# Mixer block: spatial gating, memory attention, state-space branch, gated feed-forward, final norm

A Trainium2 kernel in raw Bass, and a series of changes to it. Each change is traced through the code, then its result is given.

The kernel streams 136 weight tiles from DRAM through two `raw` slots: the sync engine loads a tile, the scalar engine rounds it into `w_hi`, Pool subtracts to get `w_lo` (`last_hi` and `last_lo` for the last tile), and the tensor engine forms three products of high and low parts per operand pair. Semaphores count each stage (`raw_loaded`, one per slot, and `w_rounded`, `w_ready`, `w_used`), and every engine waits for the count that belongs to its tile. Each engine runs its own program, with `Fori` loops for the repeated rounds, and only the semaphores order one engine against another. Buffers stand at fixed offsets, and a region serves several in turn: the bytes at `o_h` first hold `h_hi` and `h_lo`, and at the end `osq`, `osum`, `spread`, `last_hi` and `last_lo`. The last two weight tiles are multiplied in two token halves, so that the final norm of one half overlaps the products of the other.

## The inputs

The reference program's inputs, by name, type and shape:

~~~text
x: float32 [1, 512, 1024]
mem: float32 [1, 256, 1024]
g_mix: float32 [1, 1024]
w_in: float32 [1, 1024, 5120]
b_gate: float32 [1, 3072]
a_re: float32 [1, 32, 64]
a_im: float32 [1, 32, 64]
log_dt: float32 [1, 32]
bm_re: float32 [1, 32, 64, 16]
bm_im: float32 [1, 32, 64, 16]
cm_re: float32 [1, 32, 16, 64]
cm_im: float32 [1, 32, 16, 64]
d_skip: float32 [1, 512]
w_glu: float32 [1, 512, 512]
b_glu: float32 [1, 512]
g_sgu: float32 [1, 512]
beta_sgu: float32 [1, 512]
w_s: float32 [1, 4, 128, 128]
b_s: float32 [1, 4, 128]
g_mem: float32 [1, 1024]
w_kv: float32 [1, 1024, 1024]
w_a_out: float32 [1, 512, 1024]
w_b_out: float32 [1, 512, 1024]
w_c_out: float32 [1, 512, 1024]
w_out: float32 [1, 1024, 1024]
g_ffn: float32 [1, 1024]
w_gate: float32 [1, 1024, 2816]
w_up: float32 [1, 1024, 2816]
w_down: float32 [1, 2816, 1024]
g_final: float32 [1024]
~~~

## The kernel

This version passes the check below. Parts that the changes do not touch are left out, as marked.

~~~python
from contextlib import ExitStack
import concourse.bass as bass
import numpy as np
from concourse import mybir
P = 128
D = 1024
T = 512
M = 256
KD = D // P
WB = 512
KB = WB // P
FF = 2816
KF = FF // P
HEADS = 4
EPS = 1e-6
SCALE = 128.0 ** -0.5
TILE = 1024
BLOCKS = 16
ROUND = 4
ROUNDS = BLOCKS // ROUND
L = 4
NC = T // L
CH = 32
T_ZA, T_ZV = 0, 4
T_QK = 8
T_VU = 16
T_J1 = 24
T_J2 = T_J1 + 6 * 4
T_GLU = T_J2 + 2
T_WO = T_J2 + 14
T_FF = T_WO + KD
T_DN = T_FF + 4 * (KF // 2)
TILES = T_DN + KF
WARM_UP = 24
RAW = 2
NS = 2
C_GMIX, C_GMEM, C_GFFN, C_GFIN = 0, 8, 16, 24
C_BGATE = 32
C_BGLU = C_BGATE + 24
C_ID = C_BGLU + 4
C_ARE = C_ID + P
C_AIM, C_LDT = C_ARE + 16, C_ARE + 32
PADDED = BLOCKS + ROUND
C_BRE = C_ARE + 48
C_BIM = C_BRE + 16 * PADDED
C_CRE = C_BIM + 16 * PADDED
C_CIM = C_CRE + 256
C_D = C_CIM + 256
N_SMALL = C_D + 16
TWO_PI = 2 * np.pi
ROUNDER = 12582912.0
PI_HI = 6.28125
PI_MID = float(np.float32(round((TWO_PI - PI_HI) * 2 ** 20) / 2 ** 20))
PI_LO = float(np.float32(TWO_PI - PI_HI - PI_MID))
HALF_PI = float(np.float32(np.pi / 2))
SIN_MAX = 3.1415925
def build(nc, xt_d, mem_d, small_d, sgu_d, w_d, out_d):
    F = mybir.dt.float32
    R = mybir.dt.float32r
    ACT = mybir.ActivationFunctionType
    ALU = mybir.AluOpType
    AX = mybir.AxisListType.X
    ds = bass.ds
    with ExitStack() as ctx:
        def sem(name):
            return ctx.enter_context(nc.semaphore(name))
        base = (nc.sbuf_base + 63) // 64 * 64
        def at(name, off, shape, dt=F):
            return nc.alloc_sbuf_tensor_at(name, shape, dt, offset=off)
# ... lines 70 to 80 left out
        o_g = o_f + 8192
        o_s = o_g + 6144
        o_d = o_s + (N_SMALL * 4 + 63) // 64 * 64
        raw = at("raw", o_raw, [P, RAW, TILE])
        w_hi = at("w_hi", o_hi, [P, NS, TILE], R)
        w_lo = at("w_lo", o_lo, [P, NS, TILE], R)
        xT = at("xT", o_x, [P, KD, T])
        h_hi = at("h_hi", o_h, [P, KD, T], R)
        h_lo = at("h_lo", o_h + 16384, [P, KD, T], R)
        osq = at("osq", o_h, [P, KD, T])
        osum = at("osum", o_h + 16384, [P, 2, T])
        spread = at("spread", o_h + 20480, [P, 4, P])
        last_hi = at("last_hi", o_h + 22528, [P, TILE], R)
        last_lo = at("last_lo", o_h + 26624, [P, TILE], R)
        memf = at("memf", o_a, [P, KD, M])
        qT = at("qT", o_a, [P, HEADS, T])
        kT = at("kT", o_a + 8192, [P, HEADS, M])
        vM = at("vM", o_a + 12288, [P, 2, WB])
        mgf = at("mgf", o_a, [P, KD, T])
        vtok = at("vtok", o_b, [P, 4, WB])
        ug = at("ug", o_b + 8192, [P, KB, T])
        sgu = at("sgu", o_b + 16384, [P, 4, WB])
        prob = at("prob", o_b + 24576, [P, 8, M])
        bb_tmp = at("bb_tmp", o_b + 24576, [P, 4, BLOCKS, 16])
        ba = [at(f"ba{i}", o_b + 2048 * i, [P, ROUND, L, CH]) for i in range(2)]
# ... lines 106 to 156 left out
        bank = [ctx.enter_context(nc.psum_tensor(f"bank{i}", [P, T], F)) for i in range(8)]
        ident = small[:, C_ID:C_ID + P]
        def fv(t):
            return t.bitcast(F)
        def flat(ap):
            return ap.rearrange("p a b -> p (a b)")
        def sems(names):
            return [sem(n) for n in names.split()]
        raw_loaded = [sem(f"raw_loaded{i}") for i in range(RAW)]
        w_rounded, w_ready, w_half = sems("w_rounded w_ready w_half")
        w_used = sem("w_used")
        x_loaded = [sem(f"x_loaded{i}") for i in range(4)]
        vec_loaded, small_loaded, mem_loaded, sgu_loaded = sems("vec_loaded small_loaded mem_loaded sgu_loaded")
        consts, wst_masked = sems("consts wst_masked")
        dve_step = sem("dve_step")
        norms = {n: dict(zip(("sq", "sum", "ssq", "std", "hi", "lo"),
                             sems(" ".join(f"{n}_{k}" for k in ("sq", "sum", "ssq", "std", "hi", "lo")))))
                 for n in ("x", "m", "f")}
        tok_ssq, tok_std, rstd_ready, mrstd_ready = sems("tok_ssq tok_std rstd_ready mrstd_ready")
        za_taken, zv_taken, zq_taken, k_taken, v_taken, zu_scaled, zu_ready = sems(
            "za_taken zv_taken zq_taken k_taken v_taken zu_scaled zu_ready")
        var_ready, vstd_ready, vln_ready = sems("var_ready vstd_ready vln_ready")
        sgu_done, sgu_taken, yb_f, yb_hi_s, yb_lo_s = sems("sgu_done sgu_taken yb_f yb_hi_s yb_lo_s")
        sc_done, mx_ready, exp_done, p_ready = sems("sc_done mx_ready exp_done p_ready")
        pt_done, pt_act, pt_dve, pv_done, o_hi_s, o_lo_s = sems("pt_done pt_act pt_dve pv_done o_hi_s o_lo_s")
# ... lines 182 to 194 left out
        OUT_DVE, OUT_POOL = range(0, 6), range(6, KD)
        HALF = T // 2
        HALVES = (slice(0, HALF), slice(HALF, T))
        def before(eng, *sems):
            for x in sems:
                eng.drain().then_inc(x, 1)
        SCORE_BANK, PT_BANK = (0, 2, 0, 0), (2, 2, 0, 2)
        SGU_BANK = (6, 7, 0, 1)
        J2_TILE = [T_J2 + t for t in (0, 1, 4, 5, 8, 9, 10, 11)]
        J2_OUT = [T_J2 + t for t in (6, 7, 12, 13)]
        WIDE_BANKS = ((1, 2), (3, 4))
        Y_BANK, G_BANK = (2, 3, 6, 7), (0, 1, 4, 5)
        class Steps:
            def __init__(self, eng, s):
                self.eng, self.s, self.base, self.n = eng, s, 0, 0
            def go(self, ins):
                ins.then_inc(self.s, 1)
                self.n += 1
            def wait(self):
                self.eng.wait_ge(self.s, self.base + self.n)
            def link(self, ins):
                self.go(ins)
                self.wait()
            def enter(self, i, per):
                self.outer, self.per = self.base + self.n, per
                self.base, self.n = self.base + self.n + i * per, 0
            def leave(self, count):
                assert self.n == self.per, self.n
                self.base, self.n = self.outer + count * self.per, 0
        block = ctx.enter_context(nc.Block())
        @block.sync
        def _(sp):
            def load_weights(s, t, tile):
                sp.dma_start(raw[:, s, :], tile).then_inc(raw_loaded[s], 16)
            def load_x(i):
                sp.dma_start(xT[:, 2 * i:2 * i + 2, :], xt_d[:, 2 * i:2 * i + 2, :]).then_inc(x_loaded[i], 16)
            sp.dma_start(small[:, 0:C_ARE], small_d[:, 0:C_ARE]).then_inc(vec_loaded, 16)
            load_x(0)
            load_weights(0, 0, w_d[0, :, :])
            load_x(1)
            load_x(2)
            load_x(3)
            load_weights(1, 1, w_d[1, :, :])
            def next_weights(t):
                sp.wait_ge(w_ready, t + 1 - RAW)
                load_weights(t % RAW, t, w_d[t, :, :])
            next_weights(2)
            sp.dma_start(memf[:, :, :], mem_d).then_inc(mem_loaded, 16)
            next_weights(3)
            sp.dma_start(small[:, C_ARE:N_SMALL], small_d[:, C_ARE:N_SMALL]).then_inc(small_loaded, 16)
            next_weights(4)
            sp.dma_start(sgu[:, :, :], sgu_d).then_inc(sgu_loaded, 16)
            next_weights(5)
            with nc.sync.Fori(3, TILES // RAW) as i:
                for s in range(RAW):
                    sp.wait_ge(w_ready, i * RAW + (s + 1 - RAW))
                    load_weights(s, i * RAW + s, w_d[ds(i * RAW + s, 1), :, :].rearrange("a p n -> p (a n)"))
            for h, tokens in enumerate(HALVES):
                for k in (0, 1, 6, 2, 3, 7, 4, 5):
                    if k in OUT_DVE:
                        sp.wait_ge(out_dve, len(OUT_DVE) * h + k + 1)
                    else:
                        sp.wait_ge(out_pool, len(OUT_POOL) * h + k - OUT_POOL[0] + 1)
                    sp.dma_start(out_d[k, :, tokens], xT[:, k, tokens]).then_inc(out_stored, 16)
            sp.wait_ge(out_stored, 2 * 16 * KD)
        @block.gpsimd
        def _(pool):
            nc.gpsimd.memset(ones[:, :], 1.0)
            nc.gpsimd.memset(eps[:, :], EPS).then_inc(consts, 1)
            def low_weights(s, t):
                pool.wait_ge(w_rounded, t + 1)
                nc.gpsimd.tensor_tensor(w_lo[:, s, :], raw[:, s, :], fv(w_hi[:, s, :]),
                                        ALU.subtract).then_inc(w_ready, 1)
            def low_weights_in_halves(s, t):
                pool.wait_ge(w_rounded, t + 1)
                for j, done in enumerate((w_half, w_ready)):
                    c = slice(j * TILE // 2, (j + 1) * TILE // 2)
                    nc.gpsimd.tensor_tensor(w_lo[:, s, c], raw[:, s, c], fv(w_hi[:, s, c]),
                                            ALU.subtract).then_inc(done, 1)
            for t in range(NS):
                low_weights_in_halves(t, t)
            with nc.gpsimd.Fori(1, T_QK // NS) as i:
                for s in range(NS):
                    low_weights(s, i * NS + s)
            pool.wait_ge(sgu_loaded, 16)
            wst = sgu[:, 3, :].rearrange("p (g t) -> p g t", g=4)
            nc.gpsimd.affine_select(out=wst, in_=wst, pattern=[[0, 4], [1, P]], compare_op=ALU.is_ge,
                                    fill=0.0, base=0, channel_multiplier=-1).then_inc(wst_masked, 1)
            with nc.gpsimd.Fori(T_QK // NS, T_J1 // NS) as i:
                for s in range(NS):
                    low_weights_in_halves(s, i * NS + s)
            with nc.gpsimd.Fori(T_J1 // NS, TILES // NS - 1) as i:
                for s in range(NS):
                    low_weights(s, i * NS + s)
            low_weights(0, TILES - 2)
            pool.wait_ge(w_rounded, TILES)
            nc.gpsimd.tensor_tensor(last_lo[:, :], raw[:, 1, :], fv(last_hi[:, :]), ALU.subtract).then_inc(w_ready, 1)
            def sum_odd(h, tokens):
                pool.wait_ge(x2_sq, KD * h + 4)
                nc.gpsimd.tensor_tensor(osum[:, 1, tokens], osq[:, 1, tokens], osq[:, 3, tokens], ALU.add
                                        ).then_inc(sum_pool, 1)
                pool.wait_ge(x2_sq, KD * h + 6)
                pool.wait_ge(sum_pool, 2 * h + 1)
                nc.gpsimd.tensor_tensor(osum[:, 1, tokens], osum[:, 1, tokens], osq[:, 5, tokens], ALU.add
                                        ).then_inc(sum_pool, 1)
            def scale_out(h, tokens):
                pool.wait_ge(o_rstd, h + 1)
                for k in OUT_POOL:
                    pool.wait_ge(xg_ready, len(OUT_POOL) * h + k - OUT_POOL[0] + 1)
                    nc.gpsimd.tensor_tensor(xT[:, k, tokens], xT[:, k, tokens], rstd[:, tokens], ALU.mult
                                            ).then_inc(out_pool, 1)
            for step in (sum_odd, scale_out):
                for h, tokens in enumerate(HALVES):
                    step(h, tokens)
        @block.scalar
        def _(act):
            def round_weights(t, m=0, per=0):
                slot = t % NS
                act.wait_ge(raw_loaded[slot], 16 * (per // 2) * m + 16 * (t // 2 + 1))
                if t >= NS:
                    act.wait_ge(w_used, per * m + (t + 1 - NS))
                nc.scalar.activation(w_hi[:, slot, :], raw[:, slot, :], ACT.Copy).then_inc(w_rounded, 1)
            def square(s, src, k, width):
                if k >= 2:
                    act.wait_ge(s["sum"], k - 1)
                nc.scalar.activation(sq[:, k % 2, 0:width], src, ACT.Square).then_inc(s["sq"], 1)
            def root(out, src):
                return nc.scalar.activation(out, src, ACT.Sqrt, bias=eps[:, 0:1], scale=1.0 / D)
            def round_tile(s, dst, src, gain, k):
                nc.scalar.activation(dst[:, k, :], src[:, k, :], ACT.Copy,
                                     scale=small[:, gain + k:gain + k + 1]).then_inc(s["hi"], 1)
            act.wait_ge(consts, 1)
            nc.scalar.activation(tstd[:, 0:1], ones[:, 0:1], ACT.Copy)
            act.wait_ge(vec_loaded, 16)
            for k in range(KD):
                if k % 2 == 0:
# ... lines 331 to 334 left out
            for k in range(KD):
                square(norms["x"], xT[:, k, :], k, T)
                if k == 3:
                    round_weights(T_ZA + 2)
            act.wait_ge(mem_loaded, 16)
            for k in range(KD):
                round_tile(norms["m"], m_hi, memf, C_GMEM, k)
# ... lines 342 to 348 left out
            act.wait_ge(tok_ssq, 1)
            root(tstd[:, :], bank[6][:, 0:4]).then_inc(tok_std, 1)
            round_weights(T_ZV)
            act.wait_ge(norms["m"]["ssq"], 1)
# ... lines 353 to 355 left out
            round_weights(T_ZV + 1)
            act.wait_ge(small_loaded, 16)
            nc.scalar.activation(s5p[:, 0, 0:16], small[:, C_LDT:C_LDT + 16], ACT.Exp).then_inc(dt_ready, 1)
            round_weights(T_ZV + 2)
# ... lines 360 to 368 left out
            for c in range(4):
                nc.scalar.activation(vtok[:, c, :], bank[4 + c][:, :], ACT.Gelu_apprx_tanh,
                                     scale=trstd[:, c:c + 1]).then_inc(zv_taken, 1)
            for t in range(2, 6):
                round_weights(T_QK + t)
            act.wait_ge(var_ready, 4)
            nc.scalar.activation(vstd[:, :], mv[:, :, 1], ACT.Sqrt, bias=eps[:, 0:1]).then_inc(vstd_ready, 1)
            for t in range(6, 10):
                round_weights(T_QK + t)
# ... lines 378 to 387 left out
            def gelu_u(c):
                act.wait_ge(zu_scaled, c + 1)
                nc.scalar.activation(ug[:, c, :], ug[:, c, :], ACT.Gelu_apprx_tanh).then_inc(zu_ready, 1)
            def take_pt(h):
                act.wait_ge(pt_done, h + 1)
                if h >= 2:
                    act.wait_ge(pv_done, h - 1)
                nc.scalar.activation(pT[:, h % 2, 0, :], bank[PT_BANK[h]][:, :], ACT.Copy).then_inc(pt_act, 1)
            def round_o(h):
                act.wait_ge(pv_done, h + 1)
                nc.scalar.activation(o_hiT[:, h, :], bank[4 + h % 2][:, :], ACT.Copy).then_inc(o_hi_s, 1)
            def round_yb(g):
                act.wait_ge(yb_f, g + 1)
                nc.scalar.activation(yb_hi[:, g, :], ug[:, g, :], ACT.Copy).then_inc(yb_hi_s, 1)
            softmax_exp(0)
            softmax_exp(1)
# ... lines 404 to 429 left out
            act.wait_ge(y_taken, 1)
            def half_tanh(buf, src, bias):
                return nc.scalar.activation(buf, src, ACT.Tanh, bias=bias, scale=0.5)
            def gate(n, m, done, col):
                act.wait_ge(j1_g, 4 * m + (done + 1))
                half_tanh(th[:, n, :], th[:, n, :], hbias[:, ds(2 * m + (col + n), 1)]).then_inc(j1_th, 1)
            with nc.scalar.Fori(0, ROUNDS) as m:
                for n in range(2):
# ... lines 438 to 460 left out
            for c in range(KB):
                nc.scalar.activation(ya_hi[:, c, :], yaf[:, c, :], ACT.Copy).then_inc(ya_hi_s, 1)
            def gate0(g):
                act.wait_ge(j2_g, g + 1)
                half_tanh(zg[:, g % 4, :], zg[:, g % 4, :], hbias[:, g:g + 1]).then_inc(j2_th, 1)
            def round_merged(g):
                act.wait_ge(j2_m, g + 1)
                nc.scalar.activation(mg_hi[:, g, :], mf[:, g % 2, :], ACT.Copy).then_inc(j2_hi, 1)
            for n in range(2):
                round_weights(T_J2 + 2 + n)
                gate0(n)
            for t in range(2):
                round_weights(T_J2 + 4 + t)
                act.wait_ge(w_used, T_GLU + t + 1)
                for c in (2 * t, 2 * t + 1):
                    if c >= 2:
                        act.wait_ge(y2_f, c - 1)
                    half_tanh(th[:, c % 2, :], bank[Y_BANK[c]][:, :], hbias[:, 24 + c:25 + c]).then_inc(glu_th, 1)
                for c in (2 * t, 2 * t + 1):
                    act.wait_ge(y2_f, c + 1)
                    nc.scalar.activation(y2_hi[:, c, :], y2f[:, c % 2, :], ACT.Copy).then_inc(y2_hi_s, 1)
            for n in range(2):
                round_weights(T_J2 + 6 + n)
# ... lines 484 to 506 left out
                def round_hidden(n):
                    act.wait_ge(ff_act, 2 * i + (n + 1))
                    nc.scalar.activation(act_hi[:, ds(2 * i + n, 1), :], actf[:, n:n + 1, :], ACT.Copy
                                         ).then_inc(ff_hi, 1)
                round_weights(T_FF + 3, i, 4)
                round_weights(T_FF + 4, i, 4)
                for n in range(2):
                    act.wait_ge(ff_g, 2 * i + (n + 2))
                    nc.scalar.activation(silu[:, n, :], silu[:, n, :], ACT.Silu).then_inc(ff_silu, 1)
                round_hidden(0)
                round_weights(T_FF + 5, i, 4)
                round_hidden(1)
                round_weights(T_FF + 6, i, 4)
            with nc.scalar.Fori(0, KF // 2 - 2) as i:
                for j in range(2):
                    round_weights(T_DN + 3 + j, i, 2)
            act.wait_ge(raw_loaded[1], 16 * (TILES // 2))
            nc.scalar.activation(last_hi[:, :], raw[:, 1, :], ACT.Copy).then_inc(w_rounded, 1)
            def square_x2(h, k):
                act.wait_ge(x2_ready, KD * h + k + 1)
                nc.scalar.activation(osq[:, k, HALVES[h]], xT[:, k, HALVES[h]], ACT.Square).then_inc(x2_sq, 1)
            def times_gain(h):
                for k in OUT_POOL:
                    act.wait_ge(x2_sq, KD * h + k + 1)
                    nc.scalar.activation(xT[:, k, HALVES[h]], xT[:, k, HALVES[h]], ACT.Copy,
                                         scale=small[:, C_GFIN + k:C_GFIN + k + 1]).then_inc(xg_ready, 1)
            def last_root(h):
                act.wait_ge(o_ssq, h + 1)
                root(tstd[:, 2 * h:2 * h + 2], bank[0][:, 0:2]).then_inc(o_std, 1)
            def take_wide(h):
                act.wait_ge(o_wide, 2 * h + 2)
                nc.scalar.activation(rstd[:, HALVES[h]], bank[WIDE_BANKS[h][1]][:, 0:HALF], ACT.Copy
                                     ).then_inc(o_rstd, 1)
            for k in range(KD):
                square_x2(0, k)
            times_gain(0)
            for k in range(KD):
                square_x2(1, k)
                if k == 3:
                    last_root(0)
            times_gain(1)
            take_wide(0)
            last_root(1)
            take_wide(1)
        @block.vector
        def _(dve):
            V = nc.vector
            steps = Steps(dve, dve_step)
            go, link = steps.go, steps.link
            def tt(out, a, b, op):
                return V.tensor_tensor(out, a, b, op)
            def add_square(s, k, width, value):
                dve.wait_ge(s["sq"], value)
                if k == 0:
                    V.tensor_copy(sqsum[:, 0:width], sq[:, 0, 0:width]).then_inc(s["sum"], 1)
                else:
                    dve.wait_ge(s["sum"], k)
                    tt(sqsum[:, 0:width], sqsum[:, 0:width], sq[:, k % 2, 0:width], ALU.add).then_inc(s["sum"], 1)
            def low_tile(s, hi, lo, src, gain, k):
                dve.wait_ge(s["hi"], k + 1)
                V.scalar_tensor_tensor(lo[:, k, :], src[:, k, :], small[:, gain + k:gain + k + 1], fv(hi[:, k, :]),
                                       ALU.mult, ALU.subtract).then_inc(s["lo"], 1)
            dve.wait_ge(vec_loaded, 16)
            for k in range(KD):
                if k % 2 == 0:
                    dve.wait_ge(x_loaded[k // 2], 16)
                low_tile(norms["x"], h_hi, h_lo, xT, C_GMIX, k)
            for k in range(KD):
                add_square(norms["x"], k, T, k + 1)
            dve.wait_ge(mem_loaded, 16)
            for k in range(KD):
                low_tile(norms["m"], m_hi, m_lo, memf, C_GMEM, k)
# ... lines 579 to 584 left out
            dve.wait_ge(tok_std, 1)
            V.reciprocal(trstd[:, :], tstd[:, :]).then_inc(rstd_ready, 1)
            for c in range(3):
                dve.wait_ge(w_used, T_ZA + c + 1)
# ... lines 589 to 597 left out
            are, aim = small[:, C_ARE:C_ARE + 16], small[:, C_AIM:C_AIM + 16]
            dve.wait_ge(small_loaded, 16)
            go(V.memset(s5p[:, 8:10, BLOCKS:PADDED], 0.0))
            dve.wait_ge(dt_ready, 1)
# ... lines 602 to 631 left out
            def wide(v, n):
                return v.unsqueeze(2).to_broadcast([P, BLOCKS, n])
# ... lines 634 to 646 left out
            def turn_squared(re, im, rs, is_):
                go(tt(T0, rs, rs, ALU.mult))
                go(tt(T1, is_, is_, ALU.mult))
                go(V.scalar_tensor_tensor(T2, rs, 2.0, is_, ALU.mult, ALU.mult))
                steps.wait()
                go(tt(re, T0, T1, ALU.subtract))
                link(V.tensor_copy(im, T2))
# ... lines 654 to 675 left out
            link(V.reciprocal(vrs[:, :], vstd[:, :]))
            dve.wait_ge(sgu_loaded, 16)
            for c in range(4):
                link(V.tensor_scalar(vtok[:, c, :], vtok[:, c, :], mv[:, c, 0:1], vrs[:, c:c + 1],
# ... lines 680 to 697 left out
            def head_scale(h):
                dve.wait_ge(exp_done, 4 * h + 4)
                link(V.reciprocal(srec[:, 4 * h:4 * h + 4], ssum[:, 4 * h:4 * h + 4]))
                for t4 in range(4):
                    i = 4 * h + t4
                    V.tensor_scalar(prob[:, i % 8, :], prob[:, i % 8, :], srec[:, i:i + 1], None, ALU.mult
                                    ).then_inc(p_ready, 1)
            def take_pt(h):
                dve.wait_ge(pt_done, h + 1)
                if h >= 2:
                    dve.wait_ge(pv_done, h - 1)
                V.tensor_copy(pT[:, h % 2, 1, :], bank[PT_BANK[h] + 1][:, :]).then_inc(pt_dve, 1)
            def low_o(h):
                dve.wait_ge(o_hi_s, h + 1)
                tt(o_loT[:, h, :], bank[4 + h % 2][:, :], fv(o_hiT[:, h, :]), ALU.subtract).then_inc(o_lo_s, 1)
            def scale_u(c):
                dve.wait_ge(w_used, T_VU + 2 * c + 2)
                tt(ug[:, c, :], bank[6 + c % 2][:, :], rstd[:, :], ALU.mult).then_inc(zu_scaled, 1)
            def gated(g):
                dve.wait_ge(sgu_done, g + 1)
                b = SGU_BANK[g]
                bias = sgu[:, 2, g * P:(g + 1) * P].unsqueeze(1).to_broadcast([P, 4, P])
                tt(prod[:, :].rearrange("p (b t) -> p b t", b=4), bank[b][:, :].rearrange("p (b t) -> p b t", b=4),
                   bias, ALU.add).then_inc(sgu_taken, 1)
                dve.wait_ge(sgu_taken, g + 1)
                dve.wait_ge(zu_ready, g + 1)
                tt(ug[:, g, :], prod[:, :], ug[:, g, :], ALU.mult).then_inc(yb_f, 1)
                dve.wait_ge(yb_f, g + 1)
            def low_yb(g):
                dve.wait_ge(yb_hi_s, g + 1)
                tt(yb_lo[:, g, :], ug[:, g, :], fv(yb_hi[:, g, :]), ALU.subtract).then_inc(yb_lo_s, 1)
            head_max(0)
            head_max(1)
            head_scale(0)
            head_scale(1)
            scale_u(0)
            take_pt(0)
            head_max(2)
            scale_u(1)
            head_scale(2)
            scale_u(2)
            take_pt(1)
            head_max(3)
            dve.wait_ge(w_used, T_VU + 7)
            for c in range(2):
                V.tensor_scalar(vM[:, c, :], bank[4 + c][:, :], mtrstd[:, c:c + 1], None, ALU.mult
                                ).then_inc(v_taken, 1)
            scale_u(3)
            head_scale(3)
            take_pt(2)
            low_o(0)
            take_pt(3)
            low_o(1)
            for g in range(4):
                gated(g)
            before(dve, j1_g, j1_merge)
            for g in range(4):
                low_yb(g)
            low_o(2)
            low_o(3)
            dve.wait_ge(yb_lo_s, 4)
            dve.wait_ge(pv_done, 4)
            for i in range(2):
                go(V.memset(ba[i][:, :, L - 1, :], 0.0))
                go(V.memset(ca[i][:, :, 0, :], 0.0))
                go(V.memset(st[i][:, :, 0:1], 0.0))
            go(V.memset(toep[:, :, :], 0.0))
            steps.wait()
            def b_powers(b0):
                for i, cb in enumerate((C_BRE, C_BIM)):
                    for g in range(2):
                        pr = slice(64 * g, 64 * g + 64)
                        src = small[pr, cb:cb + 16 * PADDED].rearrange("p (b h) -> p b h", h=16)[:, ds(b0, 4), :]
                        go(V.tensor_copy(ba[i][pr, :, L - 1, 16 * g:16 * g + 16], src))
                steps.wait()
                dre, dim, q = decay_of(b0)
                for j in range(L - 2, -1, -1):
                    go(tt(q[0], ba[0][:, :, j + 1, :], dre, ALU.mult))
                    go(tt(q[1], ba[1][:, :, j + 1, :], dim, ALU.mult))
                    go(tt(q[2], ba[1][:, :, j + 1, :], dre, ALU.mult))
                    go(tt(q[3], ba[0][:, :, j + 1, :], dim, ALU.mult))
                    steps.wait()
                    go(tt(ba[0][:, :, j, :], q[0], q[1], ALU.subtract))
                    link(tt(ba[1][:, :, j, :], q[2], q[3], ALU.add))
            def decay_of(b0):
                return (*(s5p[:, i, :][:, ds(b0, 4)].unsqueeze(2).to_broadcast([P, ROUND, CH]) for i in (8, 9)),
                        [rot[j][:, :, 0:CH] for j in range(4)])
            b_powers(0)
            def blk(v, m):
                return v[:, ds(4 * m, 4)]
            with nc.vector.Fori(0, ROUNDS) as m:
                steps.enter(m, 75)
                dve.wait_ge(y_done, m + 1)
                for i, cc in enumerate((C_CRE, C_CIM)):
                    for g in range(2):
                        pr = slice(64 * g, 64 * g + 64)
                        src = small[pr, cc:cc + 256].rearrange("p (b h) -> p b h", h=16)[:, ds(4 * m, 4), :]
                        go(V.tensor_copy(ca[i][pr, :, 0, 16 * g:16 * g + 16], src))
                steps.wait()
                dre, dim, q = decay_of(4 * m)
                for j in range(1, L + 1):
                    go(tt(q[0], ca[0][:, :, j - 1, :], dre, ALU.mult))
# ... lines 800 to 809 left out
                def scale_gate(n, idx):
                    dve.wait_ge(w_used, 6 * m + (T_J1 + (0, 1, 3, 4)[idx] + 1))
                    dve.wait_ge(j1_merge, 4 * m + (1 if idx < 2 else idx))
                    tt(th[:, n, :], bank[n][:, :], rstd[:, :], ALU.mult).then_inc(j1_g, 1)
                scale_gate(0, 0)
                scale_gate(1, 1)
                def merge(first, n):
                    val = 4 * m + ((0 if first else 2) + n + 1)
                    dve.wait_ge(w_used, 6 * m + (T_J1 + (3 if first else 6)))
                    dve.wait_ge(j1_th, val)
                    dst = mgf[:, ds(2 * m + n, 1), :].rearrange("p a t -> p (a t)")
# ... lines 821 to 878 left out
            def scale_gate0(g):
                dve.wait_ge(w_used, J2_TILE[g] + 1)
                if g >= 4:
                    dve.wait_ge(j2_prod, g - 3)
                tt(zg[:, g % 4, :], bank[G_BANK[g % 4]][:, :], rstd[:, :], ALU.mult).then_inc(j2_g, 1)
# ... lines 884 to 895 left out
            def low_merged(g):
                dve.wait_ge(j2_hi, g + 1)
                tt(mg_lo[:, g, :], mf[:, g % 2, :], fv(mg_hi[:, g, :]), ALU.subtract).then_inc(j2_lo, 1)
            scale_gate0(0)
            for c in range(KB):
                dve.wait_ge(ya_hi_s, c + 1)
                tt(ya_lo[:, c, :], yaf[:, c, :], fv(ya_hi[:, c, :]), ALU.subtract).then_inc(ya_lo_s, 1)
            scale_gate0(1)
            for t in range(2):
# ... lines 905 to 910 left out
                for c in (2 * t, 2 * t + 1):
                    dve.wait_ge(y2_hi_s, c + 1)
                    tt(y2_lo[:, c, :], y2f[:, c % 2, :], fv(y2_hi[:, c, :]), ALU.subtract).then_inc(y2_lo_s, 1)
            dve.wait_ge(y2_lo_s, KB)
            for h4 in (0, 4):
# ... lines 916 to 927 left out
            with nc.vector.Fori(0, 2) as i:
                for c in range(4):
# ... lines 930 to 934 left out
                    V.scalar_tensor_tensor(h_lo[:, ds(4 * i + c, 1), :].rearrange("p a t -> p (a t)"), xi,
                                           small[:, ds(4 * i + (C_GFFN + c), 1)],
                                           fv(h_hi[:, ds(4 * i + c, 1), :]).rearrange("p a t -> p (a t)"),
                                           ALU.mult, ALU.subtract).then_inc(s["lo"], 1)
                    dve.wait_ge(s["sq"], 4 * i + (c + 1))
                    dve.wait_ge(s["sum"], 4 * i + (c + 1))
# ... lines 941 to 971 left out
            def spread_root(h):
                dve.wait_ge(o_std, h + 1)
                c = slice(2 * h, 2 * h + 2)
                link(V.reciprocal(trstd[:, c], tstd[:, c]))
                tt(spread[:, c, :], ident.unsqueeze(1).to_broadcast([P, 2, P]),
                   trstd[:, c].unsqueeze(2).to_broadcast([P, 2, P]), ALU.mult).then_inc(diag_ready, 1)
            def scale_out(h, tiles):
                dve.wait_ge(o_wide, 2 * h + 1)
                for k in tiles:
                    V.scalar_tensor_tensor(xT[:, k, HALVES[h]], xT[:, k, HALVES[h]],
                                           small[:, C_GFIN + k:C_GFIN + k + 1], bank[WIDE_BANKS[h][0]][:, 0:HALF],
                                           ALU.mult, ALU.mult).then_inc(out_dve, 1)
# ... lines 984 to 1002 left out
        def _(pe):
            mm = nc.tensor.matmul
            def product(out, a, b, first, last):
                mm(out, a[0], b[0], start=first, stop=False)
                mm(out, a[0], b[1], start=False, stop=False)
                return mm(out, a[1], b[0], start=False, stop=last)
            def weight(slot, k, c0, n, width):
                lo = k * width + c0
                return w_hi[:, slot % NS, lo:lo + n], w_lo[:, slot % NS, lo:lo + n]
            def pair(hi, lo, k):
                return hi[:, k, :], lo[:, k, :]
            def column_tile(out, slot, x, kn, c0=0, width=P):
                for k in range(kn):
                    ins = product(out, weight(slot, k, c0, P, width), x(k), k == 0, k == kn - 1)
                return ins
            def tile_ready(t):
                pe.wait_ge(w_ready, t + 1)
            def h(k):
                return pair(h_hi, h_lo, k)
            def column_tile_in_halves(t, out, x):
                pe.wait_ge(w_half, t + 1 if t < NS else t - T_QK + NS + 1)
                for k in range(KD):
                    if k == KD // 2:
                        tile_ready(t)
                    ins = product(out, weight(t, k, 0, P, P), x(k), k == 0, k == KD - 1)
                return ins
            def square_sum(s, b, width, count):
                pe.wait_ge(s["sum"], count)
                mm(bank[b][:, 0:width], ones[:, :], sqsum[:, 0:width], start=True, stop=True).then_inc(s["ssq"], 1)
            def token_sum(n):
                for t in range(n):
                    ins = mm(bank[6][:, t:t + 1], sqsum[:, t * P:(t + 1) * P], ones[:, 0:1], start=True, stop=True)
                ins.then_inc(tok_ssq, 1)
            def h_when_ready(k):
                pe.wait_ge(norms["x"]["lo"], k + 1)
                return h(k)
# ... lines 1039 to 1070 left out
            def scores(head):
                for half in range(2):
                    b = SCORE_BANK[head] + half
                    for j in range(2):
                        t0 = (2 * half + j) * P
                        ins = mm(bank[b][:, j * M:(j + 1) * M], qT[:, head, t0:t0 + P], kT[:, head, :],
                                 start=True, stop=True)
                    ins.then_inc(sc_done, 1)
# ... lines 1079 to 1086 left out
            def values(head):
                pe.wait_ge(pt_act, head + 1)
                pe.wait_ge(pt_dve, head + 1)
                for half in range(2):
                    ins = mm(bank[4 + head % 2][:, :], vM[:, half, head * P:(head + 1) * P], pT[:, head % 2, half, :],
                             start=half == 0, stop=half == 1)
                ins.then_inc(pv_done, 1)
# ... lines 1094 to 1104 left out
            def zu(c):
                if c >= 2:
                    pe.wait_ge(zu_scaled, c - 1)
                column_tile_in_halves(T_VU + 2 * c + 1, bank[6 + c % 2][:, :], h).then_inc(w_used, 1)
# ... lines 1109 to 1149 left out
            values(3)
            pe.wait_ge(sgu_taken, 4)
            pe.wait_ge(pt_act, 4)
            before(pe, y_done)
            with nc.tensor.Fori(0, ROUNDS) as m:
                def gate(j, b, free):
                    pe.wait_ge(w_ready, 6 * m + (T_J1 + j + 1))
                    pe.wait_ge(j1_g, 4 * m + free)
                    column_tile(bank[b][:, :], j, h, KD).then_inc(w_used, 1)
                def outs(j0, hi, lo, ready, free):
                    pe.wait_ge(w_ready, 6 * m + (T_J1 + j0 + 1))
                    for n in range(2):
                        pe.wait_ge(j1_merge, 4 * m + free[n])
                        pe.wait_ge(ready, HEADS)
                        ins = column_tile(bank[2 + n][:, :], j0, lambda k: pair(hi, lo, k), KB, n * P, 2 * P)
                    ins.then_inc(w_used, 1)
# ... lines 1166 to 1196 left out
            def gate0(g):
                tile_ready(J2_TILE[g])
                if g >= 4:
                    pe.wait_ge(j2_g, g - 3)
                column_tile(bank[G_BANK[g % 4]][:, :], J2_TILE[g] % NS, h, KD).then_inc(w_used, 1)
# ... lines 1202 to 1225 left out
            with nc.tensor.Fori(0, 2) as i:
                def merged(k):
                    pe.wait_ge(j2_lo, k + 1)
                    return pair(mg_hi, mg_lo, k)
                for c in range(4):
                    pe.wait_ge(x1_ready, 4 * i + (c + 1))
                    pe.wait_ge(w_ready, 4 * i + (T_WO + c + 1))
                    column_tile(bank[c][:, :], c, merged if c == 0 else lambda k: pair(mg_hi, mg_lo, k), KD
                                ).then_inc(w_used, 1)
            def feed(i, g, free):
                for n in range(2):
                    pe.wait_ge(free, 2 * i + 1)
                    pe.wait_ge(w_ready, 4 * i + (T_FF + 2 * g + n + 1))
                    column_tile(bank[2 * g + n][:, :], n, h, KD).then_inc(w_used, 1)
            for n in range(2):
# ... lines 1241 to 1250 left out
            def down(slot, n, x, first, last):
                return product(bank[n][:, :], weight(slot, 0, n * P, P, 0), x, first, last)
            for k in range(2):
                tile_ready(T_DN + k)
                for n in (4, 5, 6, 7, 0, 1, 2, 3):
                    if k == 0 and n == 0:
                        pe.wait_ge(ff_g, KF + 1)
                        pe.wait_ge(ff_u, KF + 1)
                    pe.wait_ge(ff_lo, k + 2)
                    ins = down(k, n, pair(act_hi, act_lo, k), k == 0, False)
                ins.then_inc(w_used, 1)
            pe.wait_ge(ff_lo, KF - 1)
            with nc.tensor.Fori(1, KF // 2 - 2) as i:
                for j in range(2):
                    pe.wait_ge(w_ready, 2 * i + (T_DN + j + 1))
                    x = [a[:, ds(2 * i + j, 1), :].rearrange("p a t -> p (a t)") for a in (act_hi, act_lo)]
                    for n in range(KD):
# ... lines 1268 to 1276 left out
            def last_products(h, n):
                cols = slice(n * P, (n + 1) * P)
                weights = ((w_hi[:, 0, cols], w_lo[:, 0, cols]), (last_hi[:, cols], last_lo[:, cols]))
                for k, w in zip((KF - 2, KF - 1), weights):
                    x = act_hi[:, k, HALVES[h]], act_lo[:, k, HALVES[h]]
                    ins = product(bank[n][:, HALVES[h]], w, x, k == KF - 2, k == KF - 1)
                ins.then_inc(dn_done, 1)
            def last_sum(h):
                pe.wait_ge(sum_dve, 3 * h + 3)
                pe.wait_ge(sum_pool, 2 * h + 2)
                pe.wait_ge(x2_sq, KD * h + KD)
                sums = (osum[:, 0, HALVES[h]], osum[:, 1, HALVES[h]], osq[:, KD - 1, HALVES[h]])
                for t in range(HALF // P):
                    for i, x in enumerate(sums):
                        ins = mm(bank[0][:, t:t + 1], x[:, t * P:(t + 1) * P], ones[:, 0:1],
                                 start=i == 0, stop=i == len(sums) - 1)
                ins.then_inc(o_ssq, 1)
            def widen(h):
                pe.wait_ge(diag_ready, h + 1)
                for b in WIDE_BANKS[h]:
                    mm(bank[b][:, 0:HALF], ones[:, :], flat(spread[:, 2 * h:2 * h + 2, :]), start=True, stop=True
                       ).then_inc(o_wide, 1)
            pe.wait_ge(ff_lo, KF + 1)
            tile_ready(TILES - 1)
            for n in range(KD):
                pe.wait_ge(part_taken, n + 1)
                last_products(0, n)
            for n in range(KD):
                pe.wait_ge(x2_ready, n + 1)
                last_products(1, n)
                if n == 3:
                    pe.wait_ge(x2_ready, KD + 1)
                    last_sum(0)
                if n == 6:
                    pe.wait_ge(x2_ready, KD + 3)
                    widen(0)
            pe.wait_ge(o_std, 1)
            last_sum(1)
            pe.wait_ge(x2_ready, KD + 5)
            widen(1)
def _stream(w_in, w_kv, w_glu, w_a, w_b, w_c, w_out, w_gate, w_up, w_down):
    tiles = []
    def columns(w, c, n=1):
        part = w[:, c * P:(c + n) * P].reshape(-1, P, n * P)
        tiles.append(part.transpose(1, 0, 2).reshape(P, TILE))
    def rows(w, k, n=1):
        tiles.append(w[k * P:(k + n) * P].reshape(n, P, -1).transpose(1, 0, 2).reshape(P, TILE))
    za, zu, zv, zq, gates = np.split(w_in, [WB, 2 * WB, 3 * WB, 4 * WB], axis=1)
# ... lines 1325 to 1357 left out
def kernel(**inputs):
# ... lines 1359 to 1361 left out
    def feature_major(x, n):
        return np.ascontiguousarray(x.reshape(n, KD, P).transpose(2, 1, 0))
    def states(v):
        return v.reshape(BLOCKS, P).T
    def vector(v):
        return v.reshape(-1, P).T
    def b_rows(v):
        return v.reshape(BLOCKS, P, 16).transpose(1, 0, 2).reshape(P, 256)
    def c_rows(v):
        return b_rows(v.transpose(0, 2, 1))
    def padded(v):
        return np.pad(v, ((0, 0), (0, 16 * ROUND)))
    skip = np.tile(a["d_skip"][0].reshape(BLOCKS, CH).T, (L, 1))
# ... lines 1375 to 1391 left out
    args = [nc.dram_tensor(n, x.shape, mybir.dt.from_np(x.dtype), kind="ExternalInput").ap()
            for n, x in arrays.items()]
    out = nc.dram_tensor("out_dram", (KD, P, T), mybir.dt.float32, kind="ExternalOutput").ap()
# ... lines 1395 to 1398 left out
~~~

## The check

Each version is built for the chip and then run in the instruction-level simulator with its race detector on. The run must end, and the outputs must be finite and agree with the reference within bounds. A version can fail by a data race (a PSUM bank conflict among them), a semaphore race, a deadlock, NaN or inf, wrong values, a read of memory that it has not written, or a refusal by the build. The simulator fills memory that was never written with NaN and refuses most reads of bytes that still belong to an earlier tile.

## Change 1, to the kernel above

~~~diff
--- before.py
+++ after.py
@@ -90,6 +90,7 @@
         osq = at("osq", o_h, [P, KD, T])
         osum = at("osum", o_h + 16384, [P, 2, T])
         spread = at("spread", o_h + 20480, [P, 4, P])
+        last_raw = at("last_raw", o_h, [P, TILE])
         last_hi = at("last_hi", o_h + 22528, [P, TILE], R)
         last_lo = at("last_lo", o_h + 26624, [P, TILE], R)
         memf = at("memf", o_a, [P, KD, M])
@@ -166,7 +167,8 @@
         w_rounded, w_ready, w_half = sems("w_rounded w_ready w_half")
         w_used = sem("w_used")
         x_loaded = [sem(f"x_loaded{i}") for i in range(4)]
-        vec_loaded, small_loaded, mem_loaded, sgu_loaded = sems("vec_loaded small_loaded mem_loaded sgu_loaded")
+        vec_loaded, small_loaded, mem_loaded, sgu_loaded, last_loaded = sems(
+            "vec_loaded small_loaded mem_loaded sgu_loaded last_loaded")
         consts, wst_masked = sems("consts wst_masked")
         dve_step = sem("dve_step")
         norms = {n: dict(zip(("sq", "sum", "ssq", "std", "hi", "lo"),
@@ -245,10 +247,13 @@
             next_weights(4)
             sp.dma_start(sgu[:, :, :], sgu_d).then_inc(sgu_loaded, 16)
             next_weights(5)
-            with nc.sync.Fori(3, TILES // RAW) as i:
+            with nc.sync.Fori(3, TILES // RAW - 1) as i:
                 for s in range(RAW):
                     sp.wait_ge(w_ready, i * RAW + (s + 1 - RAW))
                     load_weights(s, i * RAW + s, w_d[ds(i * RAW + s, 1), :, :].rearrange("a p n -> p (a n)"))
+            next_weights(TILES - 2)
+            sp.wait_ge(w_used, T_DN)
+            sp.dma_start(last_raw[:, :], w_d[TILES - 1, :, :]).then_inc(last_loaded, 16)
             for h, tokens in enumerate(HALVES):
                 for k in (0, 1, 6, 2, 3, 7, 4, 5):
                     if k in OUT_DVE:
@@ -261,8 +266,8 @@
         def _(pool):
             nc.gpsimd.memset(ones[:, :], 1.0)
             nc.gpsimd.memset(eps[:, :], EPS).then_inc(consts, 1)
-            def low_weights(s, t):
-                pool.wait_ge(w_rounded, t + 1)
+            def low_weights(s, t, rounded=None):
+                pool.wait_ge(w_rounded, t + 1 if rounded is None else rounded)
                 nc.gpsimd.tensor_tensor(w_lo[:, s, :], raw[:, s, :], fv(w_hi[:, s, :]),
                                         ALU.subtract).then_inc(w_ready, 1)
             def low_weights_in_halves(s, t):
@@ -286,9 +291,10 @@
             with nc.gpsimd.Fori(T_J1 // NS, TILES // NS - 1) as i:
                 for s in range(NS):
                     low_weights(s, i * NS + s)
-            low_weights(0, TILES - 2)
-            pool.wait_ge(w_rounded, TILES)
-            nc.gpsimd.tensor_tensor(last_lo[:, :], raw[:, 1, :], fv(last_hi[:, :]), ALU.subtract).then_inc(w_ready, 1)
+            pool.wait_ge(w_rounded, TILES - 1)
+            nc.gpsimd.tensor_tensor(last_lo[:, :], last_raw[:, :], fv(last_hi[:, :]), ALU.subtract
+                                    ).then_inc(w_ready, 1)
+            low_weights(0, TILES - 2, TILES)
             def sum_odd(h, tokens):
                 pool.wait_ge(x2_sq, KD * h + 4)
                 nc.gpsimd.tensor_tensor(osum[:, 1, tokens], osq[:, 1, tokens], osq[:, 3, tokens], ALU.add
@@ -517,11 +523,14 @@
                 round_weights(T_FF + 5, i, 4)
                 round_hidden(1)
                 round_weights(T_FF + 6, i, 4)
-            with nc.scalar.Fori(0, KF // 2 - 2) as i:
+            with nc.scalar.Fori(0, KF // 2 - 3) as i:
                 for j in range(2):
                     round_weights(T_DN + 3 + j, i, 2)
-            act.wait_ge(raw_loaded[1], 16 * (TILES // 2))
-            nc.scalar.activation(last_hi[:, :], raw[:, 1, :], ACT.Copy).then_inc(w_rounded, 1)
+            round_weights(T_DN + KF - 3)
+            act.wait_ge(last_loaded, 16)
+            nc.scalar.activation(last_hi[:, :], last_raw[:, :], ACT.Copy).then_inc(w_rounded, 1)
+            round_weights(T_DN + KF - 2)
+            nc.scalar.activation(tstd[:, :], trstd[:, :], ACT.Sqrt)
             def square_x2(h, k):
                 act.wait_ge(x2_ready, KD * h + k + 1)
                 nc.scalar.activation(osq[:, k, HALVES[h]], xT[:, k, HALVES[h]], ACT.Square).then_inc(x2_sq, 1)
~~~

The last weight tile now loads into `last_raw`, laid over `h_hi` and `osq`, under `last_loaded`, and is split before tile `TILES - 2`; a `Sqrt` into `tstd` is added. Two things are to be checked: whether all reads of `h_hi` precede the `last_raw` load and its reads precede the `osq` writes, and whether each `w_rounded` and `w_ready` count matches the swapped tile order.

`last_raw` takes 4096 bytes per partition at `o_h`: rows 0 and 1 of `h_hi` and of `osq`. Its load follows `sp.wait_ge(w_used, T_DN)`. `w_used` rises once per tile, and 114 covers tiles 0 to 113, the last that `feed` multiplies by `h`. Matmuls complete in program order (the Trainium skill, "TensorE: Matmul & The Clock Gate"), so the tensor engine is done with `h_hi`. The vector engine's printed reads of `h_hi` make `h_lo`, which those products read, so they are over too and `h_hi` is dead. Both readers of `last_raw` finish before `w_ready` reaches 136, which `tile_ready(TILES - 1)` demands before `last_products`, whose sums `square_x2` later squares into `osq`.

The scalar loop ends at tile 132 and `T_DN + KF - 3` is 133, so `w_rounded` is 134; `last_hi` makes 135 and tile 134 makes 136. Pool waits for 135 before `last_lo` and 136 before tile 134. Slot 1 gets 67 loads (1072 awaited), slot 0 gets 68 (1088). The `last_raw` load needs only `w_ready` at 133 and `w_used` at 114, and neither count depends on anything that the scalar engine does after it starts to await that load (`w_ready` at 133 needs `w_rounded` at 133), so no circle closes. The `Sqrt` fills `tstd`, which `root` overwrites before `o_std` releases each pair of columns.

Verdict: it passes the check.

Result: the version passed the check.

## Change 2, on top of change 1

~~~diff
--- before.py
+++ after.py
@@ -253,7 +253,7 @@
                     load_weights(s, i * RAW + s, w_d[ds(i * RAW + s, 1), :, :].rearrange("a p n -> p (a n)"))
             next_weights(TILES - 2)
             sp.wait_ge(w_used, T_DN)
-            sp.dma_start(last_raw[:, :], w_d[TILES - 1, :, :]).then_inc(last_loaded, 16)
+            sp.dma_start(last_raw[:, :], w_d[TILES - 1, :, :]).then_inc(raw_loaded[1], 16)
             for h, tokens in enumerate(HALVES):
                 for k in (0, 1, 6, 2, 3, 7, 4, 5):
                     if k in OUT_DVE:
~~~

The DMA that fills `last_raw` now increments `raw_loaded[1]` instead of `last_loaded`. Two things are to be checked: whether the scalar engine's wait for `last_loaded` to reach 16 before it reads `last_raw` can be met, and whether the `raw_loaded[1]` values that `round_weights` awaits still mean that the tile in `raw[:, 1, :]` has landed.

`last_loaded` has no increment left, since the changed DMA held its only one. `act.wait_ge(last_loaded, 16)` therefore sees 0 for ever: `w_rounded` stops at 134, Pool waits for 135, `w_ready` stops at 134, and `tile_ready(TILES - 1)` needs 136. That is a deadlock, but it stands behind `round_weights(T_DN + KF - 3)` in the scalar program.

That call rounds tile 133 and waits for `raw_loaded[1]` at 16 * 67 = 1072. Its load is issued in the sync loop at `i` = 66, `s` = 1, and takes the semaphore from 1056 to 1072. Before the `last_raw` load the sync engine waits only for `w_ready` at 133, which means tile 132 is split, and for `w_used` at 114. Neither shows that tile 133 has landed or that the scalar engine has passed its wait. Both loads can be in flight on one semaphore. Each of the 16 DMA engines adds 1 as its own share lands (the Trainium skill, "DMA: Bandwidth & Descriptors"), so increments of the `last_raw` load can complete 1072 while part of `raw[:, 1, :]` is stale. This semaphore race on `raw_loaded[1]` is met first.

Verdict: it fails with a semaphore race.

Result: the version failed with a semaphore race.

~~~text
SemaphoreRace: SP (I-184) increments semaphore 101:raw_loaded1 from 1072 to 1088 and is not ordered after Activation (I-1043)'s wait for it >= 1072, which can be met by SP (I-178) (incremented it to 1072) and also by this update: on hardware the wait may pass after either.
~~~

## Change 3, on top of change 1

~~~diff
--- before.py
+++ after.py
@@ -291,10 +291,9 @@
             with nc.gpsimd.Fori(T_J1 // NS, TILES // NS - 1) as i:
                 for s in range(NS):
                     low_weights(s, i * NS + s)
-            pool.wait_ge(w_rounded, TILES - 1)
-            nc.gpsimd.tensor_tensor(last_lo[:, :], last_raw[:, :], fv(last_hi[:, :]), ALU.subtract
-                                    ).then_inc(w_ready, 1)
-            low_weights(0, TILES - 2, TILES)
+            low_weights(0, TILES - 2)
+            pool.wait_ge(w_rounded, TILES)
+            nc.gpsimd.tensor_tensor(last_lo[:, :], raw[:, 1, :], fv(last_hi[:, :]), ALU.subtract).then_inc(w_ready, 1)
             def sum_odd(h, tokens):
                 pool.wait_ge(x2_sq, KD * h + 4)
                 nc.gpsimd.tensor_tensor(osum[:, 1, tokens], osq[:, 1, tokens], osq[:, 3, tokens], ALU.add
~~~

The Pool engine again runs `low_weights(0, TILES - 2)` first, then computes `last_lo` from `raw[:, 1, :]` instead of `last_raw`, after `w_rounded` reaches `TILES`. Two things are to be checked: whether `w_rounded` at `TILES - 1` means that `w_hi[:, 0, :]` holds tile `TILES - 2`, and whether `raw[:, 1, :]` holds the same tile that was rounded into `last_hi`.

The scalar engine in the version it starts from rounds tile 133 (`w_rounded` 134), then copies `last_raw` into `last_hi` (135), then rounds tile 134 into `w_hi[:, 0, :]` (136). `low_weights(0, TILES - 2)` uses its default wait, `t + 1` = 135, which the `last_hi` copy satisfies. Of the printed waits, only the one in `round_weights(T_DN + KF - 2)` is for `w_used` at 133, the sign that the tensor engine has finished tile 132 in slot 0. Before count 135 the scalar engine has waited for `w_used` at 132 at most, which covers tile 131. Pool can therefore write `w_lo[:, 0, :]` while matmuls of tile 132 are still reading it: a data race. The values can be wrong too, since `w_hi[:, 0, :]` may still hold the rounded tile 132.

`raw[:, 1, :]` was last loaded in the sync loop at `i` = 66, `s` = 1, with tile 133; tile 135 goes to `last_raw` only. `last_hi` is rounded from `last_raw`, so `last_lo` becomes tile 133 minus the rounded tile 135. This second fault stands behind `low_weights` in Pool's program, so the race on `w_lo` is met first.

Verdict: it fails with a data race.

Result: the version failed with a data race.

~~~text
RaceCondition: Single-core race (core 0)
WRITE(w_lo_51) without proper synchronization with prior op READ(w_lo_51) which is PE instruction #3372, but this WRITE is only synchronized with PE instructions through #3369.
Prior Instruction I-4234 :  PE Matmult out=[dt.float32@bank0_set:[[512, 128], [1, 512]]] in=[dt.float32r@act_hi_100_set+9216:[[11264, 128], [1, 512]], dt.float32r@w_lo_51_set:[[2048, 128], [1, 128]]] start_tensor_calc=False stop_tensor_calc=False tile_size=(128, 128) tile_position=(0, 0) 
Current Instruction I-284 :  PL TensorTensor wait:S[w_rounded]>=135 out=[dt.float32r@w_lo_51_set:[[2048, 128], [1, 1024]]] in=[dt.float32@raw_49_set:[[2048, 128], [1, 1024]], dt.float32@w_hi_50_set:[[2048, 128], [1, 1024]]] op=AluOpType.subtract  update:S[w_ready]++1
~~~
